# A change to a kernel

A Trainium2 kernel in raw Bass. Each change is traced through the code before it is run; then its result is given, and at the end why.

## The inputs

From the reference program:

~~~python
D_MODEL = 1024
BATCH = 1
SEQ = 2048
DEPTH = 1
DEC_BATCH = 8
DEC_SEQ = 8
PAST_LEN = 16384
PAGE_SIZE = 128
N_MEM = 256
MIX_WIDTH = 2 * D_MODEL
ML_WIDTH = D_MODEL
ML_HEADS = 4
ML_HEAD_DIM = ML_WIDTH // ML_HEADS
CONV_CH = D_MODEL // 2
CONV_K = 3
XA_WIDTH = D_MODEL // 2
XA_HEADS = 4
XA_HEAD_DIM = XA_WIDTH // XA_HEADS
CHUNK = 64
EPS = 1e-6
IN_SIZES = [ML_WIDTH] * 5 + [ML_HEADS, ML_HEADS] + [CONV_CH] * 4 + [XA_WIDTH] * 2
IN_COLS = sum(IN_SIZES)
kernel_name = "hybrid_mlstm_shortconv_memxattn_step"
_drawn_inputs = setup_inputs
def setup_inputs(seed: int = 0) -> dict:
    key = jax.random.key(seed)
    ks = jax.random.split(key, 20)
    nrm = jax.random.normal
    f32 = jnp.float32
    x_prompt = nrm(ks[0], (BATCH, SEQ, D_MODEL), f32)
    x_sample = nrm(ks[1], (DEC_BATCH, DEC_SEQ, D_MODEL), f32)
    state_mlstm_C = 0.05 * nrm(ks[2], (DEPTH, DEC_BATCH, ML_HEADS, ML_HEAD_DIM, ML_HEAD_DIM), f32)
    state_mlstm_n = 0.5 * nrm(ks[3], (DEPTH, DEC_BATCH, ML_HEADS, ML_HEAD_DIM), f32)
    state_mlstm_m = jax.random.uniform(ks[4], (DEPTH, DEC_BATCH, ML_HEADS), f32, 0.0, 4.0)
    state_conv = 0.5 * nrm(ks[5], (DEPTH, DEC_BATCH, CONV_K - 1, CONV_CH), f32)
    cache_mem_k = nrm(ks[6], (DEPTH, DEC_BATCH, N_MEM, XA_HEADS, XA_HEAD_DIM), f32)
    cache_mem_v = nrm(ks[7], (DEPTH, DEC_BATCH, N_MEM, XA_HEADS, XA_HEAD_DIM), f32)
    mem_prompt = nrm(ks[8], (BATCH, N_MEM, D_MODEL), f32)
    g_norm = 1.0 + 0.05 * nrm(ks[9], (DEPTH, D_MODEL), f32)
    w_in = nrm(ks[10], (DEPTH, D_MODEL, IN_COLS), f32) * D_MODEL ** -0.5
    forget_bias = jnp.tile(jnp.linspace(3.0, 6.0, ML_HEADS, dtype=f32), (DEPTH, 1))
    b_if = jnp.concatenate([0.1 * nrm(ks[11], (DEPTH, ML_HEADS), f32),
                            forget_bias + 0.1 * nrm(ks[12], (DEPTH, ML_HEADS), f32)], axis=-1)
    g_head = 1.0 + 0.05 * nrm(ks[13], (DEPTH, ML_WIDTH), f32)
    conv_w = nrm(ks[14], (DEPTH, CONV_K, CONV_CH), f32) * CONV_K ** -0.5
    conv_b = 0.02 * nrm(ks[15], (DEPTH, CONV_CH), f32)
    g_mem = 1.0 + 0.05 * nrm(ks[16], (DEPTH, D_MODEL), f32)
    w_mem_kv = nrm(ks[17], (DEPTH, D_MODEL, 2 * XA_WIDTH), f32) * D_MODEL ** -0.5
    w_out = nrm(ks[18], (DEPTH, MIX_WIDTH, D_MODEL), f32) * MIX_WIDTH ** -0.5
    g_final = 1.0 + 0.05 * nrm(ks[19], (D_MODEL,), f32)
    return {"x_prompt": x_prompt, "x_sample": x_sample,
            "state_mlstm_C": state_mlstm_C, "state_mlstm_n": state_mlstm_n,
            "state_mlstm_m": state_mlstm_m, "state_conv": state_conv,
            "cache_mem_k": cache_mem_k, "cache_mem_v": cache_mem_v,
            "mem_prompt": mem_prompt,
            "g_norm": g_norm, "w_in": w_in, "b_if": b_if, "g_head": g_head,
            "conv_w": conv_w, "conv_b": conv_b, "g_mem": g_mem, "w_mem_kv": w_mem_kv,
            "w_out": w_out, "g_final": g_final}
def setup_inputs(seed=0):
    import zlib
    import numpy as np
    out = dict(_drawn_inputs(seed))
    spreads = {}
    factors = {'g_head': 2.912, 'conv_b': 8.0, 'cache_mem_k': 3.737, 'cache_mem_v': 2.917}
    for name, (base, spread) in spreads.items():
        noise = np.random.default_rng([zlib.crc32(name.encode()), seed]).standard_normal(out[name].shape)
        drawn = base * np.exp(spread * noise) if base else spread * noise
        out[name] = __import__('jax').numpy.asarray(drawn.astype(out[name].dtype))
    for name, factor in factors.items():
        out[name] = (out[name] * factor).astype(out[name].dtype)
    return out
~~~

## The kernel

This version passes the check below. Parts that the changes do not touch are left out, as marked.

~~~python
from contextlib import ExitStack
import concourse.bass as bass
from concourse import mybir
F32 = mybir.dt.float32
F32R = mybir.dt.float32r
ALU = mybir.AluOpType
ACT = mybir.ActivationFunctionType
AX = mybir.AxisListType
P = 128
D = 1024
KD = D // P
T = 2048
DB, DT = 8, 8
TS = DB * DT
TT = T + TS
NT = T // P
H = 4
HD = 256
# ... lines 19 to 27 left out
KM = 8
WORK_PARTS = [(0, 1024), (1024, 1536), (1536, 2048)]
class Semaphores:
    def __init__(self, nc):
        self.nc, self.made, self.phase = nc, {}, 0
    def __getitem__(self, name):
        if name not in self.made:
            self.made[name] = self.nc.alloc_semaphore(f"{name}_{self.phase}")
# ... lines 36 to 41 left out
def wait(eng, sem, value):
    if isinstance(value, int) and value <= 0:
        return
    eng.wait_ge(sem, value)
def layer(nc, x_prompt, x_sample, st_C, st_n, st_m, st_conv, mem_k, mem_v, mem_prompt,
# ... lines 47 to 50 left out
    with ctx:
        S = Semaphores(nc)
# ... lines 53 to 55 left out
        def sb(c, name, shape, dt=F32, side="left"):
            return c.enter_context(nc.sbuf_tensor(name, shape, dt, side=side))
        w = dict(
            qk=dram("scr_qk", (16, P, TT)), xa=dram("scr_xa", (8, P, TT)), vo=dram("scr_vo", (16, P, TT)), z=dram("scr_z", (8, P, TT)),
# ... lines 60 to 65 left out
        bank = [ctx.enter_context(nc.psum_tensor(f"bank{i}", [P, 512], F32)) for i in range(8)]
        ident = sb(ctx, "ident", [P, P])
        columns = gate_columns(lambda *a: sb(ctx, *a))
        raw = sb(ctx, "raw", [P, KD, 512])
        work = sb(ctx, "work", [P, 2120])
        with ExitStack() as c:
            xf = sb(c, "xf", [P, 7, 4, HALF])
        with ExitStack() as c:
# ... lines 74 to 79 stand in the diff
            xh = sb(c01, "xh", [P, 7, 4, HALF], F32R)
            xl = sb(c01, "xl", [P, 7, 4, HALF], F32R)
            with ExitStack() as c:
                prep(nc, S, lambda *a: sb(c, *a), bank, ident, w, xf, xh, xl, raw, work, x_prompt, x_sample,
                     g_norm, mem_prompt, g_mem, w_mem_kv, w_in, mk_prompt, mv_prompt)
            with ExitStack() as c:
                project(nc, S, lambda *a: sb(c, *a), bank, ident, w, xf, convw, wstage, xh, xl, raw, work, columns, late, x_prompt, x_sample,
                        g_norm, w_in, w_out, b_if, g_head, conv_w, conv_b, st_conv, st_m, conv_prompt, conv_sample,
                        m_prompt, m_sample)
        S.phase_done()
        area = sb(ctx, "area", [P, AREA])
        nT = sb(ctx, "nT", [P, 2, DB * H])
        mask, smask = sb(ctx, "mask", [P, P]), sb(ctx, "smask", [P, 4 * DT])
        with ExitStack() as c:
# ... lines 94 to 104 stand in the diff
                sg=sb("sg", [P, 3, 2, H]))
def qk_tiles(raw):
    return raw.ap().rearrange("p k n -> p (k n)").rearrange("p (s f t) -> p s f t", s=2, f=16)
def late_weights(raw):
    return raw.ap().rearrange("p (k a) n -> p k (a n)", a=2)
# ... lines 110 to 123 left out
    at = a - PASS * s
# ... lines 125 to 133 left out
def prep(nc, S, sb, bank, ident, w, xf, xh, xl, raw, work, x_prompt, x_sample, g_norm, mem_prompt, g_mem,
# ... lines 135 to 141 left out
    sq = sb("sq", [P, D])
# ... lines 143 to 199 left out
    def _(act):
# ... lines 201 to 223 left out
        for i in range(4):
            act.wait_ge(S["kv_copied"], i + 1)
            st, kv = i // 2, i % 2
# ... lines 227 to 264 left out
    def _(pe):
        pe.wait_ge(S["ident_ready"], 1)
        done = [0]
# ... lines 268 to 314 left out
    at = FIRST_COLUMN[kind] + 2 * P * i
    return [(slice(0, 2 * P), rows[:, :, at:at + 2 * P])]
class Chain:
    def __init__(self, eng, sem, base=0):
        self.eng, self.sem, self.base, self.n = eng, sem, base, 0
# ... lines 320 to 365 left out
def project(nc, S, sb, bank, ident, w, xf, convw, wstage, xh, xl, raw, work, columns, late, x_prompt, x_sample, g_norm, w_in, w_out, b_if,
# ... lines 367 to 426 left out
        s, at = q // UNITS_A_PASS, place(q) - after
# ... lines 428 to 431 left out
        to, at = {"qk": (w["qk"], 2 * i), "v": (w["vo"], 2 * i), "o": (w["vo"], 8 + 2 * i), "z": (w["z"], 2 * i),
                  "qx": (w["xa"], 2 * i), "zx": (w["xa"], 4 + 2 * i), "cv": (w["yc"], i)}[kind]
# ... lines 434 to 445 left out
    def _(sp):
# ... lines 447 to 459 left out
        def store(q):
            if q < 0 or JOBS[q][1] == "gate":
                return
            kind, p = JOBS[q][1], CN.pair[q] % 2
            for n in stored_rows(kind)[::-1]:
                if kind in ("z", "zx"):
                    sp.wait_ge(S["post"], CN.posted[q][0] + 2 - n)
                elif kind == "cv":
                    sp.wait_ge(S["post"], CN.posted[q][0] + 1)
                else:
                    sp.wait_ge(S["out_dve"], 3 * CN.pair[q] + (2 if n else 3))
                    if n:
                        sp.wait_ge(S["out_pool"], CN.pair[q] + 1)
                sp.dma_start(dest(q, n), stage[:, p, n, :]).then_inc(late if q == N - 1 else S[f"stored{p}{n}"], 16)
# ... lines 474 to 576 left out
    def _(pool):
# ... lines 578 to 596 left out
        def add(q):
            if JOBS[q][1] == "gate":
                return
            r = CN.pair[q]
            pool.wait_ge(S["snap"], 4 * r + 4)
            before_write(pool, q, 1)
            pool.tensor_tensor(outputs(q)[1][1], snap[:, 3, :], snap[:, 1, :], ALU.add).then_inc(S["out_pool"], 1)
# ... lines 604 to 620 left out
        def sums(q):
# ... lines 622 to 624 left out
            done = sum(len(pieces(x + 1, i)) for x in range(s + 1) for i in range(6))
# ... lines 626 to 725 left out
    def _(act):
# ... lines 727 to 830 left out
        def squares(q):
# ... lines 832 to 839 left out
            done = turned_before(s, i)
# ... lines 841 to 876 left out
    def _(dve):
# ... lines 878 to 890 left out
        def evacuate(q, i):
# ... lines 892 to 896 left out
            out, src, add, n = {3: (c11, h, 0, 0), 5: (c12, g, 2, 1), 6: (c21, h, 3, 0)}[i]
# ... lines 898 to 1058 left out
        dve.memset(columns["sg"][:, 0:2], 0.0).then_inc(S["gate_set"], 1)
        dve.memset(columns["sg"][:, 2:3], 1.0).then_inc(S["gate_set"], 1)
# ... lines 1061 to 1076 left out
TILES = NT + 1
SAMPLE_JOBS = {7: 0, 11: 1}
AREA = 8200
def tile_slots(area):
    br = [area[:, at:at + 1024].rearrange("p (a h t) -> p a h t", a=2, h=H) for at in (0, 4096)]
    vo = area[:, 1024:3072].rearrange("p (f t) -> p f t", f=16)
    z = area[:, 3072:4096].rearrange("p (f t) -> p f t", f=8)
    v1 = [area[:, at:at + 1028].rearrange("p (h e) -> p h e", h=H) for at in (5120, 6148)]
    return br, vo, z, v1, area[:, 7176:8200]
def load_gates(sp, w, br, t, sem):
    c = slice(t * P, (t + 1) * P)
    sp.dma_start(br[t % 2][:, 0, :, :], w["negr"][:, c].partition_broadcast(P)).then_inc(sem, 16)
# ... lines 1089 to 1095 stand in the diff
    kraw = raw.ap().rearrange("p (b a) d -> p b a d", a=2)
    late_h, late_l = sb("x_wx_h", [P, 4, D], F32R), sb("x_wx_l", [P, 4, D], F32R)
    conv_h, conv_l = convw[:, 0], convw[:, 1]
    wxh, wxl = ([*(c[:, k, :] for k in range(4)), *(a[:, k, :] for k in range(4))]
                for c, a in ((conv_h, late_h), (conv_l, late_l)))
# ... lines 1101 to 1106 stand in the diff
    pr = four(area[:, 0:1024])
    pT = area[:, 1024:2048].rearrange("p (h s t) -> p h s t", h=H, s=2)
    mv = area[:, 2048:3072].rearrange("p (s e) -> p s e", s=2)
    xq = (xq0, four(area[:, 3072:3584]))
    xz = (four(area[:, 3584:4096]), four(area[:, 4096:4608]))
    yc = (yc0, four(area[:, 4608:5120]))
    xst = four(area[:, 5120:5632])
# ... lines 1114 to 1122 stand in the diff
        if t in SAMPLE_JOBS:
            jobs.append(("s", SAMPLE_JOBS[t]))
        jobs.append(("t", t))
    at = {job: n for n, job in enumerate(jobs)}
    s_at = [at["s", 0], at["s", 1]]
    def due(t):
        if t + 1 >= NT:
            return []
        return list(range(at["t", t] + 1, at["t", t + 1] + 1))
    WM_FIRST = 10
# ... lines 1133 to 1136 left out
    def width(t):
        return P if t < NT else TS
# ... lines 1139 to 1141 left out
    def _(sp):
# ... lines 1143 to 1150 left out
        def load_c(t):
            if 0 < t < TILES:
                wait(sp, S["cv_split"], t - 1)
                sp.dma_start(yc[t % 2][:, :, 0:width(t)], w["yc"][:, :, cols(t)].rearrange("f p t -> p f t")).then_inc(S[f"yc_loaded{t % 2}"], 16)
        def load_x(t):
            if t < TILES:
                wait(sp, S[f"acc_stored{t % 2}"], 16 * (t // 2))
                src = tile_rows(x_rows, t) if t < NT else x_smp
# ... lines 1159 to 1165 stand in the diff
        load_c(1)
        load_x(0)
        load_x(1)
        load_z(1)
        load_q(2)
        sp.dma_start(nrow[:, :], st_n[0].rearrange("b h d -> (b h) d")).then_inc(S["s_n_loaded"], 16)
        for t in range(TILES):
# ... lines 1173 to 1178 stand in the diff
            if t >= 1:
                store(t - 1)
                load_x(t + 1)
            if t == WM_FIRST:
                sp.wait_ge(S["s_K_turned"], 2 * DB)
                for a in range(2):
                    sp.dma_start(qk_tiles(raw)[:, a, :, :],
# ... lines 1186 to 1203 stand in the diff
        pool.memset(smask[:, :], 0.0).then_inc(S["mask_zero"], 1)
        pool.wait_ge(S["mask_zero"], 2)
        pool.affine_select(out=mask[:, :], in_=mask[:, :], compare_op=ALU.is_ge, fill=MASKED, base=0,
                           pattern=[[1, P]], channel_multiplier=-1).then_inc(S["mask_ready"], 1)
        pool.affine_select(out=smask[:, :], in_=smask[:, :], compare_op=ALU.is_ge, fill=MASKED, base=0,
                           pattern=[[32, 4], [1, DT]], channel_multiplier=-1).then_inc(S["mask_ready"], 1)
        pool.wait_ge(S["mask_ready"], 2)
        pool.affine_select(out=smask[:, :], in_=smask[:, :], compare_op=ALU.is_ge, fill=MASKED, base=0,
                           pattern=[[-32, 4], [0, DT]], channel_multiplier=1).then_inc(S["mask_ready"], 1)
        pool.wait_ge(S["mask_ready"], 3)
        for b in range(DB):
# ... lines 1215 to 1220 left out
            pool.dma_start(kraw[:, b % 4, :, :], mem_k[0, b].rearrange("(a s) h d -> s a (h d)", s=P)).then_inc(S[f"s_K_loaded{b % 4}"], 16)
            pool.dma_start(V[:, b, :, :], mem_v[0, b].rearrange("(a s) h d -> s a (h d)", s=P)).then_inc(S[f"s_V_loaded{b // 4}"], 16)
# ... lines 1223 to 1353 left out
    def _(act):
        def wx_high(k):
            act.activation(wxh[k], late_weights(raw)[:, k - 4, :], ACT.Copy).then_inc(S["wx_high"], 1)
        def conv_high(t):
            if t < TILES:
                wait(act, S[f"yc_loaded{t % 2}"], 16 * ((t + 1) // 2))
                wait(act, S["cv_used"], t)
                act.activation(yh[:, 0:4, 0:width(t)], yc[t % 2][:, :, 0:width(t)], ACT.Copy).then_inc(S["cv_high"], 1)
        def xa_high(t):
# ... lines 1363 to 1367 left out
            act.activation(yh[:, 4:8, 0:width(t)], xst[:, :, :] if t < NT else sy[:, :, :], ACT.Copy).then_inc(S["xa_high"], 1)
        def exps(n):
# ... lines 1370 to 1373 left out
            for g in range(4):
                act.activation(pr[:, g, :], bank[SCORE[g // 2]][:, (g % 2) * NM:(g % 2 + 1) * NM], ACT.Exp,
                               bias=nb[:, g:g + 1], scale=XA_SCALE, accum_out=sums[:, g:g + 1]).then_inc(S["exp_ready"], 1)
        def p_back(n):
            wait(act, S["pv_summed"], sum(k == "t" for k, _ in jobs[:n]))
            wait(act, S["s_pv_summed"], sum(k == "s" for k, _ in jobs[:n]))
            for i in range(2):
                act.wait_ge(S["p_turned"], 2 * n + i + 1)
                act.activation(pT[:, 2 * i:2 * i + 2, :, :],
                               bank[TURN[i]].ap().rearrange("p (h s t) -> p h s t", h=2, s=2), ACT.Copy).then_inc(S["pT_ready"], 1)
        def key_back(b, half):
            if 0 <= b < DB:
                act.wait_ge(S["s_K_turned"], 2 * b + half + 1)
                act.activation(KT[:, b, 2 * half:2 * half + 2, :], bank[SPARE].ap().rearrange("p (h s) -> p h s", h=2),
                               ACT.Copy).then_inc(S["s_KT_ready"], 1)
        def wm_high(k):
# ... lines 1390 to 1397 stand in the diff
        wx_high(5)
        wx_high(6)
        p_back(0)
# ... lines 1401 to 1403 left out
        for t in range(TILES):
# ... lines 1405 to 1409 left out
            for n in todo:
# ... lines 1411 to 1415 left out
                else:
# ... lines 1417 to 1419 left out
                    act.activation(pvs.rearrange("p j e -> p (j e)"), bank[PV][:, :], ACT.Copy).then_inc(S["s_pv_copied"], 1)
                    key_back(t - 1, 1)
            if not todo:
                key_back(t - 1, 1)
            if t == 0:
# ... lines 1425 to 1433 stand in the diff
        def wx_low(k):
            dve.wait_ge(S["wx_high"], k - 3)
            dve.tensor_tensor(wxl[k], late_weights(raw)[:, k - 4, :], wxh[k].bitcast(F32), ALU.subtract).then_inc(S["wx_low"], 1)
# ... lines 1437 to 1443 stand in the diff
                dve.wait_ge(S["cv_high"], t + 1)
                dve.tensor_tensor(yl[:, 0:4, 0:width(t)], yc[t % 2][:, :, 0:width(t)], yh[:, 0:4, 0:width(t)].bitcast(F32),
                                  ALU.subtract).then_inc(S["cv_split"], 1)
# ... lines 1447 to 1451 left out
        def largest(n):
# ... lines 1453 to 1459 left out
            dve.tensor_scalar(nb[:, :], mx[:, :], -XA_SCALE, None, ALU.mult).then_inc(S["nb_ready"], 1)
        def normalise(n):
# ... lines 1462 to 1466 left out
            for g in range(4):
                dve.tensor_scalar(pr[:, g, :], pr[:, g, :], rsum[:, g:g + 1], None, ALU.mult).then_inc(S["p_ready"], 1)
        def gate(t):
# ... lines 1470 to 1472 left out
            dve.scalar_tensor_tensor(xst[:, :, :], bank[PV].ap().rearrange("p (h t) -> p h t", h=H), 0.5,
                                     xz[t % 2], ALU.mult, ALU.mult).then_inc(S["xa_gated"], 1)
        def gate_samples(i):
            dve.wait_ge(S["s_pv_turned"], i + 1)
            for j in range(4):
                c = slice((4 * i + j) * DT, (4 * i + j + 1) * DT)
                dve.scalar_tensor_tensor(sy[:, :, c], bank[SPARE].ap().rearrange("p (j h x) -> p j h x", j=4, h=H)[:, j, :, 0:DT],
                                         0.5, sxa[:, 4:8, c], ALU.mult, ALU.mult).then_inc(S["s_gated"], 1)
        def add(t):
            r = slice(0, width(t))
            dve.wait_ge(S[f"x_loaded{t % 2}"], 16 * (t // 2 + 1))
            for n in range(2):
                c = slice(512 * n, 512 * (n + 1))
                dve.wait_ge(S["out_summed"], 2 * t + n + 1)
                dve.tensor_tensor(res[r, t % 2, c], res[r, t % 2, c], bank[OUT[n]][r, :], ALU.add).then_inc(S["res_added"], 1)
# ... lines 1488 to 1492 left out
        wx_low(6)
        conv_low(1)
        largest(1)
# ... lines 1496 to 1502 stand in the diff
            xa_low(t)
            if t:
                conv_low(t + 1)
            todo = due(t)
            for n in todo:
                largest(n + 1)
# ... lines 1509 to 1517 stand in the diff
def front_of(t):
# ... lines 1519 to 1525 stand in the diff
    ACC = 3
    UNIT_LOADS = 12
    qk = qk_tiles(raw)
    gc, wsc, emc, wcb = (columns[x] for x in ("gc", "wsc", "emc", "wcb"))
    br, vo, z, v1, th0 = tile_slots(area)
    th = [th0, wide[:, 0:1024]]
# ... lines 1532 to 1535 left out
    acc = wide[:, 3072:6144].rearrange("p (a e) -> p a e", a=ACC)
    junk = wide[:, 6144:7168]
    sq, sz, sbr = (wide[:, at:at + 128].rearrange("p (r d x) -> p r d x", r=2, d=2) for at in (7168, 7296, 7424))
# ... lines 1539 to 1546 left out
    sC = sb("m_s_C", [P, 2, 4, 2, HE])
    sv = sb("m_s_v", [P, 2, 4, HE])
    so = sb("m_s_o", [P, 2, HD])
    svo_wide, svo_last = wide[:, 7808:8192], sb("m_s_vo", [P, P])
    svo = [*(svo_wide[:, a * P:(a + 1) * P] for a in range(3)), svo_last[:, :]]
    skp = sb("m_s_kp", [P, 2, 2, P])
    snm, sW, ssw = (wide[:, at:at + SG] for at in (7552, 7584, 7616))
    sqs = wide[:, 7648:7712].rearrange("p (d x) -> p d x", d=2)
    sgc, swsc, semc = (columns["sg"][:, n] for n in range(3))
# ... lines 1556 to 1561 left out
    def width(t):
        return P if t < NT else TS
    def unit(u):
        return u // 4, u % 4
    def updates_before(t):
        return 8 * t + 8 * sum(back_of(x) is not None for x in range(t))
    def vo_bank(t, g):
# ... lines 1569 to 1574 stand in the diff
            if t >= NT:
                return
            p, c = t % 2, slice(t * P, (t + 1) * P)
            if t >= 2:
                sp.wait_ge(S["st_summed"], t - 1)
# ... lines 1580 to 1586 stand in the diff
                sp.wait_ge(S["vo_turned"], 4 * t)
                load_rows(sp, w, "vo", vo, t, S["vo_loaded"])
        def gates(t):
            if 0 < t < NT:
                sp.wait_ge(S["y_split"], 2 * t)
                load_rows(sp, w, "z", z, t, S["z_loaded"])
        def residual(s):
# ... lines 1594 to 1621 stand in the diff
            for d in range(2):
# ... lines 1623 to 1631 stand in the diff
        for t in range(NT):
            early(t + 2)
            residual(t)
            if back_of(t - 1) is not None:
# ... lines 1636 to 1645 stand in the diff
        sp.dma_start(n_prompt[0, 0].rearrange("h (a p) -> p h a", p=P), C[:, :, :, HD]).then_inc(S["state_stored"], 16)
        store_unit(UNITS - 1)
        sp.wait_ge(S["s_n_out"], 1)
# ... lines 1649 to 1653 left out
    def _(pool):
        def ahead(t):
            if t >= NT:
                return
# ... lines 1658 to 1664 stand in the diff
            for h in range(H if t else 0):
                wait(pool, S["num_summed"], 4 * (t - 1) + h + 1 if t >= 2 else 0)
                pool.tensor_tensor(qs[:, 2 * h:2 * h + 2, :], qk[:, p, 2 * h:2 * h + 2, :],
                                   br[p][:, 1, h, :].unsqueeze(1).broadcast_to([P, 2, P]),
# ... lines 1669 to 1675 stand in the diff
            pool.tensor_tensor(sqs[:, :, :], sq[:, p, :, :], sbr[:, p, 1, :].unsqueeze(1).broadcast_to([P, 2, SG]),
                               ALU.mult).then_inc(S["s_qs_ready"], 1)
        steps = [0]
        def power(ready, value, ss, ms, out, scale, done):
            pool.wait_ge(S[ready], value)
            pool.tensor_scalar(ms, ss, scale, EPS, ALU.mult, ALU.add).then_inc(S["pool_step"], 1)
            steps[0] += 1
            pool.wait_ge(S["pool_step"], steps[0])
            n = out.shape[1]
            pool.tensor_tensor(out, ms, half[:, 0:n], ALU.pow).then_inc(S[done], 1)
# ... lines 1686 to 1692 stand in the diff
            ahead(t + 1)
            power("squares_ready", 4 * t + 4, ssq[:, :], msq[:, :], rinv[:, :], 0.25 / HD, "rinv_ready")
            if back_of(t) is not None:
                power("s_squared", back_of(t) + 1, sssq[:, :], smsq[:, :], srinv[:, :], 0.25 / HD, "s_rinv_ready")
# ... lines 1697 to 1703 left out
    def _(pe):
# ... lines 1705 to 1737 left out
        def update(t, j):
            wait(pe, S["C_updated"], updates_before(t) + j - 1)
            if j == 1:
                wait(pe, S["s_y_out"], 2 * units_before(t))
                if back_of(t) is not None:
                    pe.wait_ge(S["s_t1_ready"], back_of(t) + 1)
                    pe.wait_ge(S["s_den_copied"], back_of(t) + 1)
# ... lines 1745 to 1768 left out
        def turn_vo(t, a):
# ... lines 1770 to 1776 left out
            for i in range(8 * a, 8 * a + 8):
                b = vo_bank(t, i // 4)
                m = pe.transpose(bank[b][:, (i % 4) * P:(i % 4 + 1) * P], vo[:, i, :], ident[:, :])
# ... lines 1780 to 1786 stand in the diff
            m.then_inc(S["s_vo_turned"], 1)
        def turn_y(t):
            pe.wait_ge(S["y_ready"], 4 * t + 4)
# ... lines 1790 to 1797 left out
        def turn_n():
            pe.wait_ge(S["s_n_kept"], UNITS)
            pe.wait_ge(S["s_y_out"], 2 * UNITS)
            for d in range(2):
                m = pe.transpose(bank[SPARE][:DB * H, d * P:(d + 1) * P], nT[:, d, :], ident[:, :])
# ... lines 1803 to 1809 stand in the diff
                pe.transpose(bank[SPARE][:, d * P:(d + 1) * P], skp[:, p, d, :], ident[:, :])
            for d in range(2):
                m = pe.matmul(bank[SPARE][:, 2 * P:2 * P + SG], skp[:, p, d, :], sq[:, p, d, :], start=(d == 0), stop=(d == 1),
# ... lines 1813 to 1829 left out
        def unit_turn_y(t, u):
# ... lines 1831 to 1834 left out
            m.then_inc(S["s_y_turned"], 1)
# ... lines 1836 to 1873 left out
    def _(act):
# ... lines 1875 to 1880 left out
        def keys(t):
# ... lines 1882 to 1884 left out
            for h in range(H):
                act.wait_ge(S["k_turned"], 2 * t + h // 2 + 1)
                act.activation(kw[:, h, :], bank[1 + h // 2][:, (h % 2) * HD:(h % 2 + 1) * HD], ACT.Copy,
                               scale=wsc[:, h, t:t + 1]).then_inc(S["kw_ready"], 1)
        def squares(t):
# ... lines 1890 to 1892 left out
            for h in range(H):
                act.wait_ge(S["t1_ready"], 4 * t + h + 1)
                wait(act, S["squares_ready"], 4 * t + h)
                act.activation(junk[:, 0:HD], th[p][:, h * HD:(h + 1) * HD], ACT.Square,
                               scale=rden[:, h:h + 1], accum_out=ssq[:, h:h + 1]).then_inc(S["squares_ready"], 1)
# ... lines 1898 to 1903 stand in the diff
                return
            p = t % 2
            wait(act, S["dC_summed"], updates_before(t - 2) + 8 if t >= 2 else 0)
            for a in range(2):
                act.wait_ge(S["vo_turned"], 4 * t + a + 1)
                act.activation(v1[p][:, 2 * a:2 * a + 2, 0:HD], bank[vo_bank(t, a)].ap().rearrange("p (h e) -> p h e", h=2),
                               ACT.Copy).then_inc(S["v_ready"], 1)
            wait(act, S["y_turned"], 2 * (t - 1))
            for a in range(2):
                act.wait_ge(S["vo_turned"], 4 * t + a + 3)
                act.activation(th[p][:, 512 * a:512 * (a + 1)], bank[vo_bank(t, 2 + a)][:, :], ACT.Tanh,
                               scale=0.5).then_inc(S["th_ready"], 1)
        def unit_vo_back(u):
            p = u % 2
            act.wait_ge(S["s_vo_turned"], u + 1)
            if u == 0:
                act.wait_ge(S["s_cleared"], 1)
            wait(act, S["s_y_turned"], u - 1)
            for j in range(4):
                rows = slice(32 * j, 32 * j + DT)
                act.activation(sv[rows, p, j, 0:HD], bank[3][rows, 0:HD], ACT.Copy).then_inc(S["s_v_ready"], 1)
            act.activation(so[:, p, :], bank[3][:, HD:2 * HD], ACT.Tanh, scale=0.5).then_inc(S["s_vo_ready"], 1)
        def y_high(t):
            wait(act, S["out_summed"], 2 * t if t < NT - 1 else 2 * (NT - 1))
            for i in range(2):
                act.wait_ge(S["y_gated"], 2 * t + i + 1)
                act.activation(yh[:, 4 * i:4 * i + 4, :], z[:, 4 * i:4 * i + 4, :], ACT.Copy).then_inc(S["y_high"], 1)
        def store(s):
            t = OUTS[s]
            act.wait_ge(S["out_ready"], s + 1)
            dst = tile_rows(y_prompt[0], t) if t < NT else y_sample.rearrange("b t d -> (b t) d")
            act.dma_start(dst, acc[0:width(t), s % ACC, :]).then_inc(S[f"y_stored{s % ACC}"], 16)
        def unit_front(u):
# ... lines 1937 to 1943 left out
            act.activation(skw[:, :, :], bank[SPARE][:, 0:2 * P].rearrange("p (d x) -> p d x", d=2), ACT.Copy,
                           scale=swsc[:, i, h:h + 1]).then_inc(S["s_kw_ready"], 1)
# ... lines 1946 to 1955 left out
        for t in range(NT):
            u = back_of(t)
            weights(t + 1)
            if t >= 2:
                out_square(t - 2)
                act.wait_ge(S["out_squared"], t - 1)
# ... lines 1962 to 1974 left out
            if t >= 2:
                store(t - 2)
        act.wait_ge(S["s_y_out"], 2 * UNITS)
# ... lines 1978 to 1987 stand in the diff
    def _(dve):
        for tile in (skp.ap(), svo_wide, svo_last[:, :]):
            dve.memset(tile, 0.0).then_inc(S["s_padded"], 1)
        for p in range(2):
            dve.memset(v1[p][:, :, HD:HE], 1.0).then_inc(S["ones"], 1)
# ... lines 1993 to 1995 left out
        def score_weights(t):
# ... lines 1997 to 2001 left out
            dve.scalar_tensor_tensor(sw[:, :, :], bank[0].ap().rearrange("p (h t) -> p h t", h=H), K_SCALE, nm,
                                     ALU.mult, ALU.mult).then_inc(S["sw_ready"], 1)
        def add(s):
            r = slice(0, width(OUTS[s]))
            dve.wait_ge(S[f"acc_loaded{s % ACC}"], 16 * (s // ACC + 1))
            for n in range(2):
                c = slice(512 * n, 512 * (n + 1))
                dve.wait_ge(S["out_summed"], 2 * s + n + 1)
                dve.tensor_tensor(acc[r, s % ACC, c], acc[r, s % ACC, c], bank[OUT[n]][r, :], ALU.add).then_inc(S["res_added"], 1)
        def final_norm(s):
            r = slice(0, width(OUTS[s]))
            if s == 0:
                dve.wait_ge(S["gf_loaded"], 16)
            dve.wait_ge(S["out_rstd"], s + 1)
            dve.scalar_tensor_tensor(acc[r, s % ACC, :], acc[r, s % ACC, :], ors[r, s:s + 1], gf[r, :],
                                     ALU.mult, ALU.mult).then_inc(S["out_ready"], 1)
        def y_gate(t):
            wait(dve, S["z_loaded"], 16 * t)
            for i in range(2):
                zi = z[:, 4 * i:4 * i + 4, :]
                dve.wait_ge(S["y_turned"], 2 * t + i + 1)
                dve.tensor_tensor(zi, bank[3 + i].ap().rearrange("p (f t) -> p f t", f=4), zi,
                                  ALU.mult).then_inc(S["y_gated"], 1)
# ... lines 2025 to 2029 left out
        def first_half(t):
            p = t % 2
            dve.wait_ge(S["th_ready"], 2 * t + 2)
            for h in range(H):
# ... lines 2034 to 2036 left out
                dve.scalar_tensor_tensor(o, o, 1.0, bank[1 + h][:, 0:HD], ALU.add, ALU.mult).then_inc(S["t1_ready"], 1)
# ... lines 2038 to 2044 left out
        def update(t, j):
# ... lines 2046 to 2055 left out
            dve.scalar_tensor_tensor(c, c, decay, bank[DC[j % 2]][:, 0:HE], ALU.mult, ALU.add).then_inc(S["C_updated"], 1)
        def second_half(t):
# ... lines 2058 to 2063 left out
            for h in range(H):
                y = th[p][:, h * HD:(h + 1) * HD]
                dve.tensor_scalar(y, y, coef[:, h:h + 1], None, ALU.mult).then_inc(S["y_ready"], 1)
        def n_of(u):
# ... lines 2068 to 2074 stand in the diff
            wait(dve, S["s_num_summed"], u)
            dve.scalar_tensor_tensor(ssw[:, :], bank[SPARE][:, 2 * P:2 * P + SG], K_SCALE, sW[:, :],
                                     ALU.mult, ALU.mult).then_inc(S["s_sw_ready"], 1)
        def unit_first_half(u):
            (i, h), p = unit(u), u % 2
            dve.wait_ge(S["s_num_summed"], u + 1)
            dve.tensor_copy(sden[:, :], bank[SPARE][:, HD:HE]).then_inc(S["s_den_copied"], 1)
            dve.scalar_tensor_tensor(so[:, p, :], so[:, p, :], 1.0, bank[SPARE][:, 0:HD], ALU.add,
                                     ALU.mult).then_inc(S["s_t1_ready"], 1)
# ... lines 2084 to 2090 left out
        def unit_second_half(u):
# ... lines 2092 to 2097 left out
            dve.tensor_copy(n_of(u), sC[:, p, :, :, HD]).then_inc(S["s_n_kept"], 1)
            dve.wait_ge(S["s_t1_ready"], u + 1)
            dve.tensor_scalar(so[:, p, :], so[:, p, :], scoef[:, :], None, ALU.mult).then_inc(S["s_y_ready"], 1)
        def unit_y_gate(u):
            i, h = unit(u)
            dve.wait_ge(S["s_y_turned"], u + 1)
            for d in range(2):
                by_seq = sy[:, 2 * h + d, SG * i:SG * (i + 1)].rearrange("p (j t) -> p j t", j=4)
                dve.tensor_tensor(by_seq, bank[SPARE][:, d * P:(d + 1) * P].rearrange("p (j x) -> p j x", j=4)[:, :, 0:DT],
                                  sz[:, u % 2, d, :].rearrange("p (j t) -> p j t", j=4), ALU.mult).then_inc(S["s_y_out"], 1)
        score_weights(0)
        dve.wait_ge(S["s_cleared"], 1)
        for j in range(4):
            dve.memset(sv[32 * j:32 * j + DT, :, j, HD:HE], 1.0).then_inc(S["ones"], 1)
        for t in range(NT):
# ... lines 2113 to 2130 left out
            if u is not None:
                unit_y_gate(u)
            y_gate(t)
# ... lines 2134 to 2142 stand in the diff
        "w_out", "g_final"]
_OUTS = [(1, T, D), (DB, DT, D), (1, 1, H, HD, HD), (1, 1, H, HD), (1, 1, H), (1, 1, 2, CC), (1, 1, NM, H, XD),
         (1, 1, NM, H, XD), (1, DB, H, HD, HD), (1, DB, H, HD), (1, DB, H), (1, DB, 2, CC)]
# ... lines 2146 to 2156 left out
~~~

## The check

Each version is built for the chip and then run in the instruction-level simulator with its race detector on. The run must end, and the outputs must be finite and agree with the reference within bounds. A version can fail by a data race, a semaphore race, a deadlock, NaN or inf, wrong values, a read of memory that it has not written, or a refusal by the build. The simulator fills memory that was never written with NaN and refuses most reads of bytes that still belong to an earlier tile.

## Change 1, to the kernel above

~~~diff
--- before.py
+++ after.py
@@ -74,6 +74,7 @@
             wide = sb(c, "m_wide", [P, 8 * D])
         convw = sb(ctx, "convw", [P, 2, 4, D], F32R)
         late = nc.alloc_semaphore("late_stored")
+        acc_late = nc.alloc_semaphore("last_sums_stored")
         with ExitStack() as c01:
             wstage = sb(c01, "wstage", [P, D])
             spare = sb(c01, "spare", [P, 640])
@@ -94,11 +95,11 @@
             kv = sb(c, "s_kv", [P, 16, D])
         wmh, wml = sb(ctx, "wm_h", [P, KM, D], F32R), sb(ctx, "wm_l", [P, KM, D], F32R)
         with ExitStack() as c:
-            attend(nc, S, lambda *a: sb(c, *a), bank, w, ident, raw, work, convw, late, area, nT, mask, smask, kv, wmh, wml, work[:, 2112:2120],
+            attend(nc, S, lambda *a: sb(c, *a), bank, w, ident, raw, work, convw, late, acc_late, area, nT, mask, smask, kv, wmh, wml, work[:, 2112:2120],
                    mem_k, mem_v, mv_prompt, w_out, x_prompt, x_sample, st_n)
         S.phase_done()
         with ExitStack() as c:
-            recur(nc, S, lambda *a: sb(c, *a), bank, w, ident, raw, work, wide, area, nT, mask, smask, columns, wmh,
+            recur(nc, S, lambda *a: sb(c, *a), bank, w, ident, raw, work, wide, acc_late, area, nT, mask, smask, columns, wmh,
                   wml, g_final, st_C, C_prompt, n_prompt, C_sample, n_sample, y_prompt, y_sample)
 def gate_columns(sb):
     return dict(gc=sb("gc", [P, H, NT]), wsc=sb("wsc", [P, H, NT]), emc=sb("emc", [P, H, NT]), wcb=sb("wcb", [P, H * NT]),
@@ -1089,7 +1090,7 @@
     sp.dma_start(br[t % 2][:, 1, :, :], w["a"][:, c].partition_broadcast(P)).then_inc(sem, 16)
 def load_rows(sp, w, name, tile, t, sem):
     sp.dma_start(tile, w[name][:, :, t * P:(t + 1) * P].rearrange("f p t -> p f t")).then_inc(sem, 16)
-def attend(nc, S, sb, bank, w, ident, raw, work, convw, late, area, nT, mask, smask, kv, wmh, wml, gh, mem_k, mem_v, mv_prompt, w_out,
+def attend(nc, S, sb, bank, w, ident, raw, work, convw, late, acc_late, area, nT, mask, smask, kv, wmh, wml, gh, mem_k, mem_v, mv_prompt, w_out,
            x_prompt, x_sample, st_n):
     KT = kv[:, 0:DB, :].rearrange("p b (h s) -> p b h s", h=H)
     V = kv[:, DB:2 * DB, :].rearrange("p b (a d) -> p b a d", a=2)
@@ -1101,6 +1102,7 @@
     res = sb("x_res", [P, 2, D])
     yh, yl = sb("x_yh", [P, KM, P], F32R), sb("x_yl", [P, KM, P], F32R)
     nrow = sb("x_nrow", [DB * H, HD])
+    wst_other = sb("x_wst", [P, D])
     def four(ap):
         return ap.rearrange("p (h t) -> p h t", h=4)
     mkT, xq0, yc0 = (four(work[:, a:b]) for a, b in WORK_PARTS)
@@ -1114,9 +1116,9 @@
     pvs = four(area[:, 5632:6144])
     sxa = area[:, 6144:6656].rearrange("p (f t) -> p f t", f=8)
     sy = four(area[:, 6656:6912])
-    wst = area[:, 6912:7936]
+    wst = (area[:, 6912:7936], wst_other[:, :])
     br, vo, z, _, _ = tile_slots(area)
-    mx, nb, sums, rsum = (sb("x_" + x, [P, H]) for x in ("mx", "nb", "sums", "rsum"))
+    mx, nb, sums, rsum = (work[:, 2048 + H * i:2048 + H * (i + 1)] for i in range(4))
     OUT, SCORE, TURN, PV, SPARE = (6, 7), (0, 1), (2, 3), 4, 5
     jobs = []
     for t in range(NT):
@@ -1159,7 +1161,8 @@
                 sp.dma_start(res[0:width(t), t % 2, :], src).then_inc(S[f"x_loaded{t % 2}"], 16)
         def store(t):
             sp.wait_ge(S["res_added"], 2 * t + 2)
-            sp.dma_start(w["acc"][t * P:t * P + width(t), :], res[0:width(t), t % 2, :]).then_inc(S[f"acc_stored{t % 2}"], 16)
+            done = acc_late if t >= NT - 1 else S[f"acc_stored{t % 2}"]
+            sp.dma_start(w["acc"][t * P:t * P + width(t), :], res[0:width(t), t % 2, :]).then_inc(done, 16)
         load_q(1)
         sp.dma_start(mv[:, :, :], mv_prompt[0, 0].rearrange("(a s) h d -> s a (h d)", s=P)).then_inc(S["values_loaded"], 16)
         load_z(0)
@@ -1173,6 +1176,11 @@
             load_q(t + 3)
             load_z(t + 2)
             load_c(t + 2)
+            for n in range(2):
+                k = 2 * (t - WM_FIRST) + n
+                if 0 <= k < KM:
+                    wait(sp, S["wm_low"], k - 1)
+                    sp.dma_start(wst[n], w_out[0, k * P:(k + 1) * P, :]).then_inc(S[f"wst_loaded{n}"], 16)
             if t == 2:
                 sp.wait_ge(late, 32)
                 sp.dma_start(sxa[:, :, :], w["xa"][:, :, T:TT].rearrange("f p t -> p f t")).then_inc(S["s_xa_loaded"], 16)
@@ -1186,18 +1194,16 @@
                                  w["qk"][:, :, a * P:(a + 1) * P].rearrange("f p t -> p f t")).then_inc(S["qk_loaded"], 16)
             if t == NT - 1:
                 sp.wait_ge(S["xa_gated"], NT)
+                sp.wait_ge(S["cv_split"], NT)
                 load_gates(sp, w, br, 0, S["first_loaded"])
+                load_gates(sp, w, br, 1, S["first_loaded"])
                 load_rows(sp, w, "vo", vo, 0, S["first_loaded"])
                 load_rows(sp, w, "z", z, 0, S["first_loaded"])
-            k = t - WM_FIRST + 1
-            if 0 <= k < KM:
-                wait(sp, S["wm_low"], k)
-                sp.dma_start(wst, w_out[0, k * P:(k + 1) * P, :]).then_inc(S["wst_loaded"], 16)
         store(NT)
         sp.wait_ge(S["qk_loaded"], 32)
-        sp.wait_ge(S["first_loaded"], 16 * 4)
-        sp.wait_ge(S["acc_stored0"], 16 * 9)
-        sp.wait_ge(S["acc_stored1"], 16 * 8)
+        sp.wait_ge(S["first_loaded"], 16 * 6)
+        sp.wait_ge(S["acc_stored0"], 16 * 8)
+        sp.wait_ge(S["acc_stored1"], 16 * 7)
     @block.gpsimd
     def _(pool):
         pool.memset(mask[:, :], 0.0).then_inc(S["mask_zero"], 1)
@@ -1390,8 +1396,8 @@
             if 0 <= k < KM:
                 if k == 0:
                     act.wait_ge(S["s_pv_summed"], 2)
-                act.wait_ge(S["wst_loaded"], 16 * (k + 1))
-                act.activation(wmh[:, k, :], wst, ACT.Copy, scale=gh[:, k:k + 1]).then_inc(S["wm_high"], 1)
+                act.wait_ge(S[f"wst_loaded{k % 2}"], 16 * (k // 2 + 1))
+                act.activation(wmh[:, k, :], wst[k % 2], ACT.Copy, scale=gh[:, k:k + 1]).then_inc(S["wm_high"], 1)
         conv_high(0)
         wx_high(4)
         exps(0)
@@ -1425,9 +1431,8 @@
                 act.wait_ge(S["s_n_turned"], 1)
                 act.activation(nT[:, :, :], bank[SPARE][:, 0:2 * DB * H].rearrange("p (d r) -> p d r", d=2),
                                ACT.Copy).then_inc(S["s_n_copied"], 1)
-            wm_high(t - WM_FIRST)
-            if t == NT:
-                wm_high(KM - 1)
+            for n in range(2):
+                wm_high(2 * (t - WM_FIRST) + n)
     @block.vector
     def _(dve):
         ch = Chain(dve, S["x_step"])
@@ -1437,7 +1442,7 @@
         def wm_low(k):
             if 0 <= k < KM:
                 dve.wait_ge(S["wm_high"], k + 1)
-                dve.scalar_tensor_tensor(wml[:, k, :], wst, gh[:, k:k + 1], wmh[:, k, :].bitcast(F32), ALU.mult,
+                dve.scalar_tensor_tensor(wml[:, k, :], wst[k % 2], gh[:, k:k + 1], wmh[:, k, :].bitcast(F32), ALU.mult,
                                          ALU.subtract).then_inc(S["wm_low"], 1)
         def conv_low(t):
             if t < TILES:
@@ -1496,7 +1501,7 @@
         normalise(1)
         wx_low(7)
         for t in range(TILES):
-            if t:
+            if t and len(due(t - 1)) < 2:
                 add(t - 1)
             if t < NT:
                 gate(t)
@@ -1509,9 +1514,9 @@
                 normalise(n + 1)
                 if jobs[n][0] == "s":
                     gate_samples(jobs[n][1])
-            wm_low(t - WM_FIRST)
-            if t == NT:
-                wm_low(KM - 1)
+                    add(t)
+            for n in range(2):
+                wm_low(2 * (t - WM_FIRST) + n)
         add(NT)
     ctx.close()
 UNITS = 8
@@ -1519,7 +1524,7 @@
     return t // 2 if t % 2 == 0 and t // 2 < UNITS else None
 def back_of(t):
     return t // 2 if t > 0 and t % 2 == 1 and t // 2 < UNITS else None
-def recur(nc, S, sb, bank, w, ident, raw, work, wide, area, nT, mask, smask, columns, wmh, wml, g_final, st_C, C_prompt,
+def recur(nc, S, sb, bank, w, ident, raw, work, wide, acc_late, area, nT, mask, smask, columns, wmh, wml, g_final, st_C, C_prompt,
           n_prompt, C_sample, n_sample, y_prompt, y_sample):
     HE = HD + 1
     SG = 4 * DT
@@ -1569,6 +1574,31 @@
         return (3, 4, 6, 7)[g] if t == 0 else (3, 4, 1, 2)[g]
     def units_before(t):
         return sum(back_of(x) is not None for x in range(t))
+    def unit_loads(u):
+        if u == 0:
+            return S["first_unit_loaded"], 16 * UNIT_LOADS
+        return S[f"unit_loaded{u % 2}"], 16 * UNIT_LOADS * ((u + 1) // 2)
+    def load_unit(dma, u):
+        if u >= UNITS:
+            return
+        (i, h), p = unit(u), u % 2
+        c = slice(T + SG * i, T + SG * (i + 1))
+        sem = unit_loads(u)[0]
+        wait(dma, S[f"s_stored{p}"], 32 * (u // 2))
+        wait(dma, S["s_y_turned"], u - 1)
+        wait(dma, S["s_vo_turned"], u)
+        for d in range(2):
+            at = slice(d * P, (d + 1) * P)
+            dma.dma_start(sC[:, p, :, d, 0:HD], st_C[0, 4 * i:4 * i + 4, h, at, :].rearrange("b p e -> p b e")).then_inc(sem, 16)
+            dma.dma_start(skp[:, p, d, :].rearrange("p (j x) -> p j x", j=4)[:, :, 0:DT],
+                         w["qk"][8 + 2 * h + d, :, c].rearrange("p (j t) -> p j t", j=4)).then_inc(sem, 16)
+        dma.dma_start(sq[:, p, :, :], w["qk"][2 * h:2 * h + 2, :, c].rearrange("f p t -> p f t")).then_inc(sem, 16)
+        dma.dma_start(sbr[:, p, 0, :], w["negr"][h:h + 1, c].partition_broadcast(P)).then_inc(sem, 16)
+        dma.dma_start(sbr[:, p, 1, :], w["a"][h:h + 1, c].partition_broadcast(P)).then_inc(sem, 16)
+        for a in range(4):
+            dma.dma_start(svo[a].rearrange("p (j x) -> p j x", j=4)[:, :, 0:DT],
+                         w["vo"][8 * (a // 2) + 2 * h + a % 2, :, c].rearrange("p (j t) -> p j t", j=4)).then_inc(sem, 16)
+        dma.dma_start(sz[:, p, :, :], w["z"][2 * h:2 * h + 2, :, c].rearrange("f p t -> p f t")).then_inc(sem, 16)
     @block.sync
     def _(sp):
         def early(t):
@@ -1580,7 +1610,7 @@
                 wait(sp, S["qs_ready"], 4 * (t - 2))
                 sp.dma_start(qk[:, p, :, :], w["qk"][:, :, c].rearrange("f p t -> p f t")).then_inc(S[f"qk_loaded{p}"], 16)
                 sp.wait_ge(S["nm_ready"], t - 1)
-            if t:
+            if t >= 2:
                 load_gates(sp, w, br, t, S[f"br_loaded{p}"])
         def values(t):
             if 0 < t < NT:
@@ -1594,28 +1624,9 @@
             if s < TILES:
                 p, t = s % ACC, OUTS[s]
                 wait(sp, S[f"y_stored{p}"], 16 * (s // ACC))
+                if t >= NT - 1:
+                    sp.wait_ge(acc_late, 32)
                 sp.dma_start(acc[0:width(t), p, :], w["acc"][t * P:t * P + width(t), :]).then_inc(S[f"acc_loaded{p}"], 16)
-        def load_unit(u):
-            if u >= UNITS:
-                return
-            (i, h), p = unit(u), u % 2
-            c = slice(T + SG * i, T + SG * (i + 1))
-            sem = S[f"unit_loaded{p}"]
-            wait(sp, S[f"s_stored{p}"], 32 * (u // 2))
-            wait(sp, S["s_y_turned"], u - 1)
-            wait(sp, S["s_vo_turned"], u)
-            for d in range(2):
-                at = slice(d * P, (d + 1) * P)
-                sp.dma_start(sC[:, p, :, d, 0:HD], st_C[0, 4 * i:4 * i + 4, h, at, :].rearrange("b p e -> p b e")).then_inc(sem, 16)
-                sp.dma_start(skp[:, p, d, :].rearrange("p (j x) -> p j x", j=4)[:, :, 0:DT],
-                             w["qk"][8 + 2 * h + d, :, c].rearrange("p (j t) -> p j t", j=4)).then_inc(sem, 16)
-            sp.dma_start(sq[:, p, :, :], w["qk"][2 * h:2 * h + 2, :, c].rearrange("f p t -> p f t")).then_inc(sem, 16)
-            sp.dma_start(sbr[:, p, 0, :], w["negr"][h:h + 1, c].partition_broadcast(P)).then_inc(sem, 16)
-            sp.dma_start(sbr[:, p, 1, :], w["a"][h:h + 1, c].partition_broadcast(P)).then_inc(sem, 16)
-            for a in range(4):
-                sp.dma_start(svo[a].rearrange("p (j x) -> p j x", j=4)[:, :, 0:DT],
-                             w["vo"][8 * (a // 2) + 2 * h + a % 2, :, c].rearrange("p (j t) -> p j t", j=4)).then_inc(sem, 16)
-            sp.dma_start(sz[:, p, :, :], w["z"][2 * h:2 * h + 2, :, c].rearrange("f p t -> p f t")).then_inc(sem, 16)
         def store_unit(u):
             (i, h), p = unit(u), u % 2
             sp.wait_ge(S["C_updated"], updates_before(2 * u + 1) + 16)
@@ -1623,9 +1634,6 @@
                 at = slice(d * P, (d + 1) * P)
                 sp.dma_start(C_sample[0, 4 * i:4 * i + 4, h, at, :].rearrange("b p e -> p b e"),
                              sC[:, p, :, d, 0:HD]).then_inc(S[f"s_stored{p}"], 16)
-        early(1)
-        sp.wait_ge(S["s_padded"], 3)
-        load_unit(0)
         values(1)
         sp.dma_start(swcb[:, :, :], w["wc"][H * NT:].rearrange("(h b) -> h b", h=H).partition_broadcast(P)).then_inc(S["s_gates_loaded"], 16)
         sp.dma_start(gf[:, :], row_bcast(g_final, P)).then_inc(S["gf_loaded"], 16)
@@ -1636,10 +1644,10 @@
                 store_unit(back_of(t - 1))
             values(t + 2)
             if t == 0:
-                load_unit(1)
+                load_unit(sp, 1)
             gates(t + 1)
             if back_of(t - 1) is not None:
-                load_unit(back_of(t - 1) + 2)
+                load_unit(sp, back_of(t - 1) + 2)
         residual(NT)
         sp.wait_ge(S["C_updated"], updates_before(NT))
         sp.dma_start(C_prompt[0, 0].rearrange("h (a p) e -> p h a e", p=P), C[:, :, :, 0:HD]).then_inc(S["state_stored"], 16)
@@ -1658,7 +1666,7 @@
             p = t % 2
             if t >= 2:
                 pool.wait_ge(S[f"qk_loaded{p}"], 16 * (t // 2))
-            wait(pool, S[f"br_loaded{p}"], 32 * ((t + 1) // 2))
+            wait(pool, S[f"br_loaded{p}"], 32 * (t // 2))
             wait(pool, S["sw_ready"], t)
             pool.tensor_tensor(nm[:, :, :], br[p][:, 0, :, :], mask[:, :].unsqueeze(1).broadcast_to([P, H, P]),
                                ALU.add).then_inc(S["nm_ready"], 1)
@@ -1669,7 +1677,7 @@
                                    ALU.mult).then_inc(S["qs_ready"], 1)
         def ahead_unit(u):
             p = u % 2
-            pool.wait_ge(S[f"unit_loaded{p}"], 16 * UNIT_LOADS * (u // 2 + 1))
+            pool.wait_ge(*unit_loads(u))
             wait(pool, S["s_w_ready"], u)
             pool.tensor_tensor(snm[:, :], sbr[:, p, 0, :], smask[:, :], ALU.add).then_inc(S["s_nm_ready"], 1)
             wait(pool, S["s_num_summed"], u)
@@ -1686,7 +1694,10 @@
         def out_norm(t):
             power("out_squared", t + 1, oss[:, t:t + 1], oms[:, t:t + 1], ors[:, t:t + 1], 1.0 / D, "out_rstd")
         ahead(0)
+        pool.wait_ge(acc_late, 32)
         pool.memset(sv.ap(), 0.0).then_inc(S["s_cleared"], 1)
+        pool.wait_ge(S["s_padded"], 3)
+        load_unit(pool, 0)
         pool.wait_ge(S["s_cleared"], 1)
         pool.wait_ge(S["set"], 2)
         for t in range(NT):
@@ -1780,7 +1791,7 @@
                 if i % 4 == 3:
                     m.then_inc(S["vo_turned"], 1)
         def unit_turn_vo(u):
-            pe.wait_ge(S[f"unit_loaded{u % 2}"], 16 * UNIT_LOADS * (u // 2 + 1))
+            pe.wait_ge(*unit_loads(u))
             pe.wait_ge(S["v_ready"], 2 * (2 * u + 1) + 2)
             for a in range(4):
                 m = pe.transpose(bank[3][:, a * P:(a + 1) * P], svo[a], ident[:, :])
@@ -1803,7 +1814,7 @@
             m.then_inc(S["s_n_back"], 1)
         def unit_front(t, u):
             p = u % 2
-            pe.wait_ge(S[f"unit_loaded{p}"], 16 * UNIT_LOADS * (u // 2 + 1))
+            pe.wait_ge(*unit_loads(u))
             wait(pe, S["C_updated"], updates_before(t + 1))
             wait(pe, S["s_y_out"], 2 * units_before(t))
             for d in range(2):
@@ -1898,6 +1909,7 @@
         def out_square(s):
             r = slice(0, width(OUTS[s]))
             act.wait_ge(S["res_added"], 2 * s + 2)
+            wait(act, S["out_squared"], s)
             act.activation(junk[r, :], acc[r, s % ACC, :], ACT.Square, accum_out=oss[r, s:s + 1]).then_inc(S["out_squared"], 1)
         def vo_back(t):
             if t >= NT:
@@ -1978,10 +1990,14 @@
         act.activation(syh[:, :, :], sy[:, :, :], ACT.Copy).then_inc(S["s_y_high"], 1)
         act.wait_ge(S["s_n_back"], 1)
         act.activation(nrow[:, :], bank[SPARE][:DB * H, 0:HD], ACT.Copy).then_inc(S["s_n_out"], 1)
-        for s in range(NT - 2, TILES):
-            out_square(s)
-            act.wait_ge(S["out_squared"], s + 1)
-            store(s)
+        out_square(NT - 2)
+        out_square(NT - 1)
+        act.wait_ge(S["out_squared"], NT)
+        store(NT - 2)
+        out_square(NT)
+        act.wait_ge(S["out_squared"], NT + 1)
+        store(NT - 1)
+        store(NT)
         for p in range(ACC):
             act.wait_ge(S[f"y_stored{p}"], 16 * len(range(p, TILES, ACC)))
     @block.vector
@@ -2068,7 +2084,7 @@
             i, h = unit(u)
             return nT.ap().rearrange("p d (b h) -> p b d h", h=H)[:, 4 * i:4 * i + 4, :, h]
         def unit_weights(u):
-            dve.wait_ge(S[f"unit_loaded{u % 2}"], 16 * UNIT_LOADS * (u // 2 + 1))
+            dve.wait_ge(*unit_loads(u))
             dve.tensor_copy(sC[:, u % 2, :, :, HD], n_of(u)).then_inc(S["s_n_set"], 1)
             dve.wait_ge(S["s_kw_ready"], u + 1)
             dve.wait_ge(S["s_w_ready"], u + 1)
@@ -2134,9 +2150,12 @@
             y_low(t)
         dve.wait_ge(S["s_y_high"], 1)
         dve.tensor_tensor(syl[:, :, :], sy[:, :, :], syh[:, :, :].bitcast(F32), ALU.subtract).then_inc(S["s_y_split"], 1)
-        for s in range(NT - 2, TILES):
-            add(s)
-            final_norm(s)
+        add(NT - 2)
+        add(NT - 1)
+        final_norm(NT - 2)
+        add(NT)
+        final_norm(NT - 1)
+        final_norm(NT)
     ctx.close()
 _INS = ["x_prompt", "x_sample", "state_mlstm_C", "state_mlstm_n", "state_mlstm_m", "state_conv", "cache_mem_k",
         "cache_mem_v", "mem_prompt", "g_norm", "w_in", "b_if", "g_head", "conv_w", "conv_b", "g_mem", "w_mem_kv",
~~~

### Trace

1. The diff in order.
 - New `acc_late` semaphore, passed to `attend` and `recur`.
 - `attend`: new `x_wst` [P, D]; `wst` becomes a pair; `mx, nb, sums, rsum` move to `work[:, 2048:2064]`; stores of tiles 15 and 16 increment `acc_late`.
 - `attend` sync: `w_out` blocks load two per trip with `wst_loaded0/1`; `br[1]` loads at t = 15; `first_loaded` goes to 96; the closing `acc_stored` waits go to 8 and 7.
 - `attend` scalar and vector: `wm_high`/`wm_low` run two per trip; `add(t)` runs early when two jobs are due.
 - `recur`: `unit_loads`, `load_unit(dma, u)`; unit 0 loads from the pool queue; `early(1)` and sync's `s_padded` wait go; `residual` waits `acc_late`; `br_loaded` count changes; the tail of out_square/add/final_norm is reordered.

2. Space in `attend`. `kv` closes before `wmh, wml`, so those two (65536 bytes) lie over it; `m_wide` likewise matches `convw` (32768).
 - Outer: ident 512, columns 1120, raw 16384, work 8480, convw 32768, area 32800, nT 256, masks 640, wm 65536: 158496 bytes.
 - Local: late_h/l 32768, res 8192, yh/yl 8192, nrow 1024, x_wst 4096: 54272.
 - Total 212768, against 224 KiB less the 16 KiB scratch that the Trainium skill's SBUF page gives, 212992. It fits narrowly on the printed tensors; a further tensor in a left-out line cannot be excluded.

3. Moved statistics. `WORK_PARTS` ends at 2048 and `gh` is 2112:2120, so 2048:2064 is clear of both. The writers (`largest`, `normalise`, `exps` with `accum_out`) keep their waits. No printed line reads those columns as something else.

4. The `wst` pair. `wst[0]` is area 6912:7936, past `sy` (ending at 6656+256 = 6912).
 - t = 10: k = 0, 1, waits of -1 and 0 are skipped. t = 11: k = 2, 3 wait `wm_low` 1 and 2, exactly the uses of k = 0 and 1. t = 13: k = 6, 7 wait 5 and 6.
 - The reader waits `16 * (k // 2 + 1)` on its own buffer's semaphore: k = 6 waits 64, four loads on buffer 0. Only one load per semaphore is in flight, since the next follows `wm_low`, which follows `wm_high`.

5. Does `wm_high` overwrite live `KT`? `wmh` block k lies over `KT` block k, `wml` over `V`. At t = 10, `due(10)` holds s1 and t11, and k = 0 waits `s_pv_summed` 2, meaning both sample jobs have read keys and values. Blocks 0 and 1 both follow it on scalar; vector's `wml` writes follow `wm_high`.

6. Sync blocking at t = 11: it waits `wm_low` 2 before `store(10)` and `load_x(12)`. `wm_low(1)` ends vector trip 10, which needs x tiles up to 10 (`load_x(10)` issued at sync trip 9) and the `wst` loads of sync trip 10. Nothing there needs sync trip 11.

7. Early `add`. `due(6)` and `due(10)` have length 2, so trips 7 and 11 skip `add`, and `add(6)`, `add(10)` run once after `gate_samples`. Trip 16 has `due(15)` empty and runs `add(15)`. The sequence is 0..16, each once, so `res_added` counts keep their meaning.
 - Could it hang? `add(10)` waits `out_summed` 22, and `largest`/`normalise` for the job after t11 now come behind it. If TensorE issued out(10) only after a step needing that `normalise`, a cycle would exist. The TensorE loop of `attend` is left out, so this remains open and supports no claim of a hang.

8. `br[1]` in `attend`. It covers area 4096:5120, which is `xz[1]` (4096:4608) and `yc[1]` (4608:5120). `xa_gated` 16 covers gates 0..15. The added `cv_split` 16 covers `conv_low(0..15)`, each after its `cv_high`, so both readers of `yc[1]` are done; tile 16 uses `yc0` in `work`. `conv_low(15)` runs in vector trip 14, so the wait can be met. Six transfers give 96.

9. `acc_stored`. Even tiles 0..14 give 8 stores, odd 1..13 give 7; `load_x(16)` waits 128, which is reached. `acc_late` receives two increments of 16 and is waited only at 32, so a partial sum from two DMAs cannot be mistaken for completion, the hazard the Trainium skill's DMA page describes. `residual` for tiles 15 and 16 waits 32 before reading `w["acc"]`.

10. Stores still reading `res` when `recur` begins. `res` occupies local bytes 32768 to 40960 of the stack that `recur` reuses. Which `recur` writes land there?
 - `sv` is cleared only after pool's `acc_late` wait. Vector's ones in `sv` and scalar's copies wait `s_cleared`.
 - `sC` for unit 0 loads on the pool queue after that wait. `load_unit(sp, 1)` waits `s_vo_turned` 1, which follows `first_unit_loaded`, hence the pool wait. `s_n_set` writes also follow `unit_loads(0)`.
 - `skp` and `svo_last` are cleared without the wait. They start 27232 and 26720 bytes after `sC` (16448 + 8224 + 2048, then + 512). With X bytes before `sC`, they are clear when X is at least 14240, and the early-written tensors before `sC` are clear when X is at most 32768. Those tensors are left out, so X is not computable; the printed placement of the waits agrees with such an X.

11. Unit loads. Four d-loop transfers, `sq`, two `sbr`, four `svo`, `sz`: 12, matching `UNIT_LOADS`. Unit 1 waits 192 on `unit_loaded1`, unit 2 waits 192 on `unit_loaded0`, unit 4 waits 384: right once unit 0 has its own semaphore. Pool, TensorE and vector all use `unit_loads` in the printed readers.
 - Removed `s_padded` wait on sync: pool waits it before writing `skp` and `svo`. Unit 1 inherits it through `first_unit_loaded` and `s_vo_turned`.

12. Removed `early(1)`. For t = 1 its printed steps load only gates, now in `first_loaded`. `ahead(1)` waits 32*0, skipped; `ahead(2)` and `ahead(3)` wait 32, one pair each. The counts agree.

13. Tail. The slots are 14%3 = 2, 15%3 = 0, 16%3 = 1, all distinct, so the early `add` does not touch a tile awaiting its norm. `residual(16)` waits `y_stored1` 80: tiles 1, 4, 7, 10, 13, stored in the loop.
 - `add(15)` before `final_norm(14)` needs only `out_summed` and `acc_loaded0`. Scalar squares 14 and 15, then waits `out_squared` 16. `store(14)` waits `out_ready` 15, which vector reaches before `add(16)`.
 - `junk` is rewritten after `wait(act, S["out_squared"], s)`, closing the overlap between back-to-back squares.

14. No printed line leads to a failure. The riskiest new access is the reuse of `res` bytes while tiles 15 and 16 are still being stored; `pool.wait_ge(acc_late, 32)` ahead of the `sv` clear and unit 0's loads closes it for the printed writers. Residual risk: unseen layout (race), the unseen TensorE order around `add(t)` (deadlock), and the few spare bytes. The forecast is a pass.

Verdict before the run: it passes the check (chance of passing: 73 in 100).

### Result

The version passed the check. It also gave the right result on a Trainium2 chip.

## Why change 1 passed

A near version failed with a data race:

~~~text
RaceCondition: Single-core race (core 0)
WRITE(m_s_v) without proper synchronization with prior op READ(x_res) that updates last_sums_stored to 16, but this WRITE only waited on last_sums_stored >= 0. The prior op is SDMA packets on HWDGE queue of SP (qSPDynamicHW) engines 0,1,2,3,4,5,6,7,8,9,10,11,12,13,14,15 (#505 on engine 0).
Prior Instruction I-19384 :  SP DMACopy wait:S[res_added_1]>=32 out=[dt.float32@scr_acc_set+1966080:[[1024, 128], [1, 1024]]] in=[dt.float32@x_res_set+1024:[[2048, 128], [1, 1024]]] queue=qSPDynamicHW mode=Copy oob_is_err=True cce_op=AluOpType.bypass single_packet=False ant_dge_precooked=True  update:S[last_sums_stored]+=16
[cut]
~~~

From that version to this one (the hunks that bear on the fault; 7 others are left out):

~~~diff
--- before.py
+++ after.py
@@ -1691,4 +1695,5 @@
             power("out_squared", t + 1, oss[:, t:t + 1], oms[:, t:t + 1], ors[:, t:t + 1], 1.0 / D, "out_rstd")
         ahead(0)
+        pool.wait_ge(acc_late, 32)
         pool.memset(sv.ap(), 0.0).then_inc(S["s_cleared"], 1)
         pool.wait_ge(S["s_padded"], 3)
~~~

The easiest place to break is the reuse of `res` bytes by `recur`. The stores of tiles 15 and 16 now increment `acc_late`, and of the stores from `res`, `attend` waits at its end only for those counted by `S["acc_stored0"]`, `16 * 8`, and `S["acc_stored1"]`, `16 * 7`. So both stores can still be reading `res` while `recur` writes its own tensors there.

The line that holds is `pool.wait_ge(acc_late, 32)` ahead of `pool.memset(sv.ap(), 0.0)`. Both DMAs give 16, so 32 means both have finished reading. Vector's ones wait `s_cleared`, scalar's copies into `sv` do so at unit 0, and unit 0's loads follow on the pool queue.

The near version lacked that line. Its message names a write of `m_s_v` that waited on `last_sums_stored >= 0`, against an SP DMA reading `x_res_set+1024` into `scr_acc_set+1966080`, which is 15 x 128 x 1024: tile 15. The writing instruction is cut off; it is likely the pool memset, the first printed writer of `sv`.

The deciding rule comes from the code and the message: a write over a DMA's source bytes must be ordered after that DMA's reads, here by a wait for its semaphore. The Trainium skill agrees that only the full count means a DMA is done.

The trace in hindsight. The forecast was right. Steps 9 and 10 decided it: 32 is the full count of two stores, and the `sv` clear waits for it. The result settles step 2's doubt about the few spare bytes and step 7's doubt about a cycle through the unseen TensorE order. Step 10 could not compute X, since tensors before `sC` are left out; the near run shows that `sv` does overlap the odd half of `res`, and the pass shows no race at `skp` or `svo_last`. Step 13 speaks of tiles where the code indexes positions through `OUTS`, whose definition is left out; its slot and semaphore counts hold for positions.

To carry over. When a change drops an end-of-phase wait for a DMA that reads SBUF, find which next-phase tensors land on those bytes and check that every write to those bytes is ordered after that DMA's reads, as here by a wait for its full count, directly or through another engine.
